# A change to a kernel

A Trainium2 kernel in raw Bass. Each change is traced through the code before it is run; then its result is given, and at the end why.

## The inputs

From the reference program:

~~~python
D_MODEL = 1024
BATCH = 1
SEQ = 512
DEPTH = 1
CONV_CH = D_MODEL
CONV_WIDTH = 31
N_HEADS = 16
HEAD_DIM = 64
ATTN_DIM = N_HEADS * HEAD_DIM
DILATION_GROUPS = ((128, 1), (512, 4), (2048, 16))
ATTN_BLOCK = 128
D_FF = 2816
FFN_CONV_WIDTH = 3
EPS = 1e-6
SPLITS = (2 * CONV_CH, 2 * CONV_CH + ATTN_DIM, 2 * CONV_CH + 2 * ATTN_DIM, 2 * CONV_CH + 3 * ATTN_DIM)
IN_COLS = 2 * CONV_CH + 3 * ATTN_DIM + 2 * D_MODEL
DEPTH_2 = 2
CHUNK = 64
Q_BLOCK = 128
N_MIXERS = 3
HEAD_DIM_2 = D_MODEL // N_HEADS
INNER = N_HEADS * HEAD_DIM_2
IDX_HEADS = 8
IDX_DIM = 64
TOPK_MAX = 256
DIFF_HEADS = N_HEADS // 2
DIFF_DIM = HEAD_DIM_2
ROPE_THETA = 10000.0
LN_EPS = 1e-5
RMS_EPS = 1e-5
ALPHA = (2.0 * DEPTH_2) ** 0.25
BETA = (8.0 * DEPTH_2) ** -0.25
A_IN = 4 * INNER + IDX_HEADS * IDX_DIM + IDX_HEADS + IDX_DIM
B_IN = 4 * INNER
C_IN = 4 * INNER
_drawn_inputs = setup_inputs
def setup_inputs(seed=0):
    out = dict(first_inputs(seed))
    for name, value in second_inputs(seed + 1).items():
        if name != "x":
            out[name + "_2"] = value
    return out
def setup_inputs(seed=0):
    import zlib
    import numpy as np
    out = dict(_drawn_inputs(seed))
    spreads = {}
    factors = {'gate_b': 8.0, 'conv_b': 3.847, 'q_norm_g': 3.914, 'k_norm_g': 3.407, 'ffn_conv_b': 3.867}
    for name, (base, spread) in spreads.items():
        noise = np.random.default_rng([zlib.crc32(name.encode()), seed]).standard_normal(out[name].shape)
        drawn = base * np.exp(spread * noise) if base else spread * noise
        out[name] = __import__('jax').numpy.asarray(drawn.astype(out[name].dtype))
    for name, factor in factors.items():
        out[name] = (out[name] * factor).astype(out[name].dtype)
    return out
~~~

## The kernel

This version passes the check below. Parts that the changes do not touch are left out, as marked.

~~~python
from contextlib import ExitStack
import concourse.bass as bass
import numpy as np
from concourse import mybir
F32 = mybir.dt.float32
F32R = mybir.dt.float32r
ALU = mybir.AluOpType
ACT = mybir.ActivationFunctionType
AX = mybir.AxisListType
P = 128
SEQ = 512
TT = SEQ // P
D = 1024
KT = D // P
HEADS = 16
HD = 64
PAIRS = HEADS // 2
CW = 31
# ... lines 19 to 29 left out
BIG = 1e30
MARK = -3e38
CREDIT = 8
SCORE_BANK, TURN_BANK, SLAB_BANK, OUT_BANK = ((0, 1), (2, 3)), (4, 5), 6, 7
CONV_STEPS = KT * CW
PHASES = [
    ("glu", 2 * KT), ("qkv", 20), ("early", 4), ("v_tail", 4), ("conv_out", 8), ("gates", 12), ("attn_out", 8), ("w_out", 8),
    ("up", 2 * FT), ("down", FT), ("idx", 5), ("q2", 8), ("kv2", 16), ("g2", 8), ("out_a", 8),
    ("qk_b", 2), ("v_b", 8), ("stick", 3 * PAIRS - 2), ("out_b", 8),
]
SLAB0, _n = {}, 0
for _name, _count in PHASES:
    SLAB0[_name] = _n
    _n += _count
SLABS = _n
SLAB_END = {name: SLAB0[name] + count for name, count in PHASES}
TILES = [
    ("glu", 16), ("qkv", 20), ("early", 4), ("v_tail", 4), ("conv_out", 8), ("gates", 12), ("attn_out", 8), ("w_out", 8),
    ("up", 2 * FT), ("down", 8), ("idx", 6), ("q2", 8), ("x_idx", 5), ("kv2", 16), ("g2", 8), ("out_a", 8),
    ("qk_b", 2), ("v_b", 8), ("stick", 3 * PAIRS - 2), ("out_b", 8),
]
TILE0, _n = {}, 8
for _name, _count in TILES:
    TILE0[_name] = _n
    _n += _count
PHASE_SLABS = dict(PHASES)
ACT_NEGATED = range(SLOTS, SLAB_END["early"])
X0, X_TURNS, X_FREE = {}, {}, {}
_hi = _turn = 0
for _name, _turned, _after in [("n1", 1, None), ("mix", 0, "gates"), ("n2", 1, "w_out"),
                               ("n3", 1, "up"), ("n4", 1, "g2")]:
    X0[_name], X_TURNS[_name] = _hi, _turn
    X_FREE[_name] = SLAB_END[_after] if _after else 0
    _hi += KT
    _turn += KT * _turned
A_EARLY, B_EARLY = 4, 2
A_FILL = 2 * [[2, 2, 0, 2], [2, 0, 2, 2], [0, 2, 2, 0]] + [[2, 2, 0, 2], [2, 0, 0, 0]] + [[4, 4]]
B_FILL = [[1, 1, 1, 1], [0, 1, 1, 1], [1, 0, 1, 1], [1, 1, 0, 1], [1, 1, 1, 0], [1, 1, 1, 1], [0, 0, 1, 0], [0, 1, 0, 0]] + [[2, 0]]
def quarters(fill, first):
    at, out = 4 * first, {}
    for i, row in enumerate(fill):
        for q, n in enumerate(row):
            out[i, q] = [((at + m) // 4, (at + m) % 4) for m in range(n)]
            at += n
    return out, at // 4
A_QUARTERS, A_SLABS = quarters(A_FILL, 0)
B_QUARTERS, B_SLABS = quarters(B_FILL, B_EARLY)
A_GATES = [(0, 0), (1, 4), (0, 1), (0, 2), (1, 5), (0, 3), (0, 4), (1, 6), (0, 5), (0, 6), (1, 7), (0, 7)]
assert A_SLABS == 16 - A_EARLY == len(A_GATES) and B_SLABS == 8
def slabs_done(table, i, q):
    return [n for n, part in table[i, q] if part == 3]
PROB_AT = [0, P, 3 * P, 6 * P]
PT_BLOCKS = 13
MB_AT = {1: 0, 2: 256, 3: 640}
MB_W = 1152
# ... lines 85 to 91 stand in the diff
def columns(widths):
    at, out = 0, {}
    for name, w in widths.items():
        out[name] = slice(at, at + w)
        at += w
    return out, at
C_AT, C_W = columns(CONSTS)
S_AT, S_W = columns(SMALL)
def program(nc, x, wstream, consts, small, lnv, out):
    with ExitStack() as ctx:
        def fixed(name, shape, dt=F32):
            return ctx.enter_context(nc.sbuf_tensor(name, shape, dt))
        sems = {}
        def sem(name):
            if name not in sems:
                sems[name] = ctx.enter_context(nc.semaphore(name))
            return sems[name]
        PSUM = ctx.enter_context(nc.psum_tensor("PSUM", [P, 8, SEQ], F32))
        W_HI = fixed("W_HI", [P, SLOTS, SLAB], F32R)
        W_LO = fixed("W_LO", [P, SLOTS, SLAB], F32R)
        X_HI = fixed("X_HI", [P, KT, SEQ], F32R)
        X_LO = fixed("X_LO", [P, KT, SEQ], F32R)
        GATE_A = fixed("GATE_A", [P, KT, SEQ])
        GATE_B = fixed("GATE_B", [P, KT, SEQ])
        CONST = fixed("CONST", [P, C_W])
        SMALLS = fixed("SMALLS", [P, S_W])
        zero = fixed("zero", [P, 1])
        eps = fixed("eps", [P, 1])
        warm = fixed("warm", [P, 1])
        half_gate_b = fixed("half_gate_b", [P, 2 * KT])
        row_ms = fixed("row_sums", [P, 2 * TT])
        qscale = fixed("qscale", [P, 1])
        X_SCALED = GATE_B[:, :, :].rearrange("p k s -> p (k s)").rearrange("p (t d) -> p t d", t=TT)
        RESIDUAL = GATE_B[:, :, :].rearrange("p k s -> p (k s)").rearrange("p (t d) -> p t d", t=TT)
        X_TOKENS = GATE_A[:, :, :].rearrange("p k s -> p (k s)").rearrange("p (t d) -> p t d", t=TT)
        scope = ExitStack()
        def tmp(name, shape, dt=F32):
            return scope.enter_context(nc.sbuf_tensor(name, shape, dt))
        with nc.sbuf_tensor("O_HI", [P, TT, D], F32R) as O_HI:
            with nc.sbuf_tensor("O_LO", [P, TT, D], F32R) as O_LO:
                pass
# ... lines 133 to 139 stand in the diff
        conv = scope.enter_context(ExitStack())
        with nc.sbuf_tensor("CONV_IN", [P, KT, SEQ + CW - 1], F32) as CONV_IN:
            pass
        CONV_LO = conv.enter_context(nc.sbuf_tensor("CONV_LO", [P, KT, SEQ], F32R))
        conv.enter_context(nc.sbuf_tensor("pad", [P, KT, CW - 1], F32))
        CONV = conv.enter_context(nc.sbuf_tensor("CONV", [P, KT, SEQ], F32))
        CONV_ROOT = conv.enter_context(nc.sbuf_tensor("CONV_ROOT", [P, 2, SEQ], F32))
        head_ms = conv.enter_context(nc.sbuf_tensor("head_ms", [P, 2 * TT, HEADS], F32))
        QK_SQ = conv.enter_context(nc.sbuf_tensor("QK_SQ", [P, 2, D], F32))
        CONV_HI = conv.enter_context(nc.sbuf_tensor("CONV_HI", [P, KT, SEQ], F32R))
        CONV_SQ = CONV_IN[:, :, 0:SEQ]
        conv.close()
        att = scope.enter_context(ExitStack())
        def attention_buffer(name, shape, dt=F32):
            return att.enter_context(nc.sbuf_tensor(name, shape, dt))
        QK_HI = attention_buffer("QK_HI", [P, 2, 2, SEQ], F32R)
        QK_LO = attention_buffer("QK_LO", [P, 2, 2, SEQ], F32R)
        V_HI = attention_buffer("V_HI", [P, TT, 2, P], F32R)
        V_LO = attention_buffer("V_LO", [P, TT, 2, P], F32R)
        PROBS = attention_buffer("PROBS", [P, 2, 10 * P])
        PT_HI = attention_buffer("PT_HI", [P, 2, PT_BLOCKS, P], F32R)
        PT_LO = attention_buffer("PT_LO", [P, 2, PT_BLOCKS, P], F32R)
        soft_stats = attention_buffer("soft_stats", [P, 3, TT, 2])
        INVERSE = attention_buffer("INVERSE", [P, SEQ])
        GATE_TANH = attention_buffer("GATE_TANH", [P, 1, SEQ])
        att.close()
        ix = scope.enter_context(ExitStack())
        def index_buffer(name, shape, dt=F32):
            return ix.enter_context(nc.sbuf_tensor(name, shape, dt))
        INDEX_Q = index_buffer("INDEX_Q", [P, TT, SEQ])
        INDEX_KW = index_buffer("INDEX_KW", [P, TT, IH + HD])
        INDEX_KW_T = index_buffer("INDEX_KW_T", [P, SEQ])
        INDEX_K = index_buffer("INDEX_K", [P, TT, P])
        INDEX_Q_T = index_buffer("INDEX_Q_T", [P, TT, SEQ])
        INDEX_K_T = index_buffer("INDEX_K_T", [P, SEQ])
        INDEX_RELU = index_buffer("INDEX_RELU", [P, 4, SEQ])
        ROPE_COS = index_buffer("ROPE_COS", [P, 2, D])
        ROPE_SIN = index_buffer("ROPE_SIN", [P, 2, D])
        INDEX_W = index_buffer("INDEX_W", [P, TT, IH])
        LARGEST = index_buffer("LARGEST", [P, 4, 8])
        ix.close()
        stick = scope.enter_context(ExitStack())
        def stick_buffer(name, shape, dt=F32):
            return stick.enter_context(nc.sbuf_tensor(name, shape, dt))
        STICK_QK_HI = stick_buffer("STICK_QK_HI", [P, 2, 2, SEQ], F32R)
        STICK_QK_LO = stick_buffer("STICK_QK_LO", [P, 2, 2, SEQ], F32R)
        STICK_V_HI = stick_buffer("STICK_V_HI", [P, TT, 2, P], F32R)
        STICK_V_LO = stick_buffer("STICK_V_LO", [P, TT, 2, P], F32R)
        TAKEN = stick_buffer("TAKEN", [P, 2, 10 * P])
        REST_ODD = stick_buffer("REST_ODD", [P, 2, SEQ])
        with nc.sbuf_tensor("NORM_GAINS", [P, 2, D], F32) as NORM_GAINS:
            pass
# ... lines 192 to 198 left out
        FFN_HI = ffn.enter_context(nc.sbuf_tensor("FFN_HI", [P, FT, SEQ], F32R))
        FFN_LO = ffn.enter_context(nc.sbuf_tensor("FFN_LO", [P, FT, SEQ], F32R))
# ... lines 201 to 218 left out
        def o_part(k):
            return slice(k * P, (k + 1) * P)
# ... lines 221 to 225 left out
        def cst(name):
            return CONST[:, C_AT[name]]
        def sml(name):
            return SMALLS[:, S_AT[name]]
        ident = cst("ident")
# ... lines 231 to 247 left out
        def _(sp):
# ... lines 249 to 254 left out
            for t in range(TT):
                parts = 2 if t == TT - 1 else 1
                for n in range(parts):
                    c = slice(n * D // parts, (n + 1) * D // parts)
# ... lines 259 to 282 left out
        def _(pe):
# ... lines 284 to 289 left out
            def transpose_x(name, src, ready):
                for t in range(TT):
                    pe.wait_ge(*ready(t))
                    for k in range(KT):
                        mm = pe.transpose(PSUM[:, k, t * P:(t + 1) * P], src[:, t, k * P:(k + 1) * P], ident)
                        if t == TT - 1:
                            mm.then_inc(sem("x_turned"), 1)
            def turn_scaled(scaled, free):
                for c in range(2):
                    if c:
                        pe.wait_ge(tile_free, free)
                    for t in range(TT):
                        if c == 0:
                            pe.wait_ge(sem("x_scaled"), scaled + t + 1)
                        for k in range(4 * c, 4 * c + 4):
                            mm = pe.transpose(PSUM[:, k, t * P:(t + 1) * P], X_TOKENS[:, t, k * P:(k + 1) * P], ident)
# ... lines 306 to 309 left out
            def f_phase(name, ready, hi=lambda k: X_HI[:, k, :], lo=lambda k: X_LO[:, k, :], upper=0, wide=False):
                s0, t0 = SLAB0[name], TILE0[name]
                def turn(i, first):
                    for j in range(4):
                        s = (s0 + 4 * i + j) % SLOTS
                        slab_ready(s0 + 4 * i + j)
                        bank = j + 4 * (i % 2) * wide
# ... lines 317 to 320 left out
                        for k in range(KT):
                            w = slice(k * P, (k + 1) * P)
                            if first and j == 0:
                                ready(k)
                            mm = mm3(PSUM[:, bank, :], W_HI[:, s, w], W_LO[:, s, w], hi(k), lo(k),
                                     k == 0, k == KT - 1)
                        mm.then_inc(slab_done, 1)
                turn(0, True)
                for i in range(1, PHASE_SLABS[name] // 4):
                    turn(i, False)
            def t_half(bank, s0, kts, hi, lo, free, ready=None, tokens=None, aside=None, slabs=None):
                pe.wait_ge(tile_free, free)
                def products(n, t):
                    s = (s0 + n) % SLOTS
                    for kk in range(2):
# ... lines 336 to 338 left out
                        a, w = slice(t * P, (t + 1) * P), slice(kk * SEQ, (kk + 1) * SEQ)
                        lh, ll = (hi[:, t, o_part(k)], lo[:, t, o_part(k)]) if hi is O_HI else (hi[:, k, a], lo[:, k, a])
                        mm = mm3(PSUM[:, bank + t, :], lh, ll, W_HI[:, s, w], W_LO[:, s, w], k == 0, k == kts - 1)
                    return mm
                def slab(n):
                    s = (s0 + n) % SLOTS
                    slab_ready(s0 + n)
                    for kk in range(2):
# ... lines 347 to 349 left out
                        for t in range(TT):
                            a, w = slice(t * P, (t + 1) * P), slice(kk * SEQ, (kk + 1) * SEQ)
                            lh, ll = (hi[:, t, o_part(k)], lo[:, t, o_part(k)]) if hi is O_HI else (hi[:, k, a], lo[:, k, a])
                            mm = mm3(PSUM[:, bank + t, :], lh, ll, W_HI[:, s, w], W_LO[:, s, w], k == 0, k == kts - 1)
# ... lines 354 to 378 left out
            def slab_quarter(n, part, s0, bank, free):
# ... lines 380 to 383 left out
                for k in range(2 * part, 2 * part + 2):
                    w = slice(k * P, (k + 1) * P)
                    mm = mm3(PSUM[:, bank, :], W_HI[:, s, w], W_LO[:, s, w], X_HI[:, k, :], X_LO[:, k, :],
# ... lines 387 to 389 left out
            def softmax_attention(a, name, table, early):
# ... lines 391 to 394 left out
                def turn_qk(i):
                    for j in range(2):
# ... lines 397 to 399 left out
                        for t in range(TT):
                            mm = pe.transpose(PSUM[:, TURN_BANK[j], t * P:(t + 1) * P], QKV[:, j, t, o_part(i)], ident)
                        mm.then_inc(sem(f"{a}_turned"), 1)
                def scores(i, q):
                    par, n, c = i % 2, (q + 1) * P, slice(q * P, (q + 1) * P)
# ... lines 405 to 407 left out
                    for part in range(3):
                        l, r = (QK_LO if part == 2 else QK_HI), (QK_LO if part == 1 else QK_HI)
                        for h in range(2):
                            d = slice(h * HD, (h + 1) * HD)
                            mm = pe.matmul(PSUM[:, SCORE_BANK[q % 2][h], 0:n], l[d, par, 0, c], r[d, par, 1, 0:n],
                                           start=part == 0, stop=part == 2)
                    mm.then_inc(sem(f"{a}_scores"), 1)
                def turn_p(i, q):
                    after(pe, f"{a}_exp", 8 * i + 2 * q + 2)
                    for h in range(2):
                        bank = TURN_BANK[q if q < 2 else h]
# ... lines 419 to 427 left out
                        at = h * (q + 1) * P if q < 2 else 0
                        for kb in range(q + 1):
                            k = PROB_AT[q] + kb * P
                            mm = pe.transpose(PSUM[:, bank, at + kb * P:at + (kb + 1) * P], PROBS[:, h, k:k + P], ident)
                        if q > 1 or h == 1:
                            mm.then_inc(sem(f"{a}_pturned"), 1)
                def turn_inverse(i):
# ... lines 435 to 438 left out
                    for q in range(TT):
                        mm = pe.transpose(PSUM[:, OUT_BANK, q * P:(q + 1) * P], INVERSE[:, o_part(q)], ident)
                    mm.then_inc(sem(f"{a}_iturned"), 1)
                def values(i):
# ... lines 443 to 445 left out
                    for h in range(2):
                        for kb in range(TT):
                            r = slice(4 * kb, 3 * kb + 4)
                            mm = mm3(PSUM[:, OUT_BANK, kb * P:], V_HI[:, kb, h, :], V_LO[:, kb, h, :],
                                     PT_HI[:, h, r, :].rearrange("p b q -> p (b q)"),
                                     PT_LO[:, h, r, :].rearrange("p b q -> p (b q)"),
                                     h == 0 and kb == 0, h == 1 and kb == TT - 1)
                    mm.then_inc(sem(f"{a}_pv"), 1)
                for n in range(early):
                    for part in range(4):
                        slab_quarter(n, part, s0, (SLAB_BANK, OUT_BANK)[n], t0)
                if a == "a":
                    pe.wait_ge(sem("q_normal"), 8)
                else:
                    pe.wait_ge(sem("rope_step"), 4 * 16)
                turn_qk(0)
                for i in range(PAIRS):
                    scores(i, 0)
                    if i:
                        turn_p(i - 1, 2)
                    fill(i, 0)
                    scores(i, 1)
                    if i:
                        turn_p(i - 1, 3)
                        turn_inverse(i - 1)
                    fill(i, 1)
                    scores(i, 2)
                    fill(i, 2)
                    if i < PAIRS - 1:
                        turn_qk(i + 1)
                    if i:
                        values(i - 1)
                    scores(i, 3)
                    turn_p(i, 0)
                    turn_p(i, 1)
                    fill(i, 3)
                turn_p(PAIRS - 1, 2)
                fill(PAIRS, 0)
                turn_p(PAIRS - 1, 3)
                turn_inverse(PAIRS - 1)
                fill(PAIRS, 1)
                values(PAIRS - 1)
            def stick_attention():
                s0, t0 = SLAB0["stick"], TILE0["stick"]
                def fill(i, q):
                    for n, part in STICK_QUARTERS[i, q]:
                        slab_quarter(n, part, s0, SLAB_BANK, t0 + n if n else t0 - 4)
                def scores(i, q):
                    par, n, c = i % 2, (q + 1) * P, slice(q * P, (q + 1) * P)
                    if q == 0:
                        after(pe, "c_qk_lo", 2 * i + 2)
                    after(pe, "c_taken", 4 * i + q - 1)
                    for part in range(3):
                        l, r = (STICK_QK_LO if part == 2 else STICK_QK_HI), (STICK_QK_LO if part == 1 else STICK_QK_HI)
                        for h in range(2):
# ... lines 501 to 509 stand in the diff
                    after(pe, "c_wt_lo", 4 * i + (0, 0, 2, 3)[q])
                    for h in range(2):
                        bank, at = (TURN_BANK[q], h * (q + 1) * P) if q < 2 else (TURN_BANK[h], 0)
                        for kb in range(q + 1):
                            k = PROB_AT[q] + kb * P
                            mm = pe.transpose(PSUM[:, bank, at + kb * P:at + (kb + 1) * P], TAKEN[:, h, k:k + P], ident)
                    mm.then_inc(sem("c_wturned"), 1)
                def values(i):
                    after(pe, "c_wt_lo", 4 * i + 4)
                    after(pe, "c_v_lo", i + 1)
                    after(pe, "c_o", i)
                    for h in range(2):
                        for kb in range(TT):
                            r = slice(4 * kb, 3 * kb + 4)
                            mm = mm3(PSUM[:, OUT_BANK, kb * P:], STICK_V_HI[:, kb, h, :], STICK_V_LO[:, kb, h, :],
                                     WT_HI[:, h, r, :].rearrange("p b q -> p (b q)"),
                                     WT_LO[:, h, r, :].rearrange("p b q -> p (b q)"),
                                     h == 0 and kb == 0, h == 1 and kb == TT - 1)
                    mm.then_inc(sem("c_pv"), 1)
                fill(0, 0)
                pe.wait_ge(tile_free, t0)
                for i in range(PAIRS):
                    scores(i, 0)
                    if i:
                        turn_w(i - 1, 2)
                        fill(i, 0)
                    scores(i, 1)
                    if i:
                        turn_w(i - 1, 3)
                    fill(i, 1)
                    scores(i, 2)
                    fill(i, 2)
                    if i:
                        values(i - 1)
                    turn_w(i, 0)
                    turn_w(i, 1)
                    scores(i, 3)
                    fill(i, 3)
                turn_w(PAIRS - 1, 2)
                s0, t0 = SLAB0["out_b"], TILE0["out_b"]
                def ready(k):
                    pe.wait_ge(sem("c_ol"), k + 1)
                pe.wait_ge(sem("c_taken"), 4 * PAIRS)
                t_half(0, s0, KT, O_HI, O_LO, t0 - 1, ready, slabs=(0,))
                turn_w(PAIRS - 1, 3)
                t_half(0, s0, KT, O_HI, O_LO, t0 - 1, ready, slabs=(1,))
                values(PAIRS - 1)
                t_half(0, s0, KT, O_HI, O_LO, t0 - 1, ready, slabs=(2, 3))
                t_half(4, s0 + KT // 2, KT, O_HI, O_LO, t0, tokens="out_b_token")
            pe.wait_ge(const_in, 32)
            transpose_x("n1", X_SCALED, lambda t: (sem("x_scaled"), t + 1))
# ... lines 561 to 568 left out
            pe.matmul(PSUM[:, 0, :], cst("ones"), CONV_SQ[:, 0, :], start=True, stop=True).then_inc(sem("conv_ms"), 1)
# ... lines 570 to 579 left out
            def turn_residual(ks, bank, ready):
                pe.wait_ge(tile_free, ready)
                for t in range(TT):
                    for k in ks:
                        mm = pe.transpose(PSUM[:, bank + k - ks[0], t * P:(t + 1) * P], RESIDUAL[:, t, k * P:(k + 1) * P], ident)
# ... lines 585 to 591 left out
            s, n = (s0 + 4) % SLOTS, IH + HD
            slab_ready(s0 + 4)
            for k in range(KT):
                w = slice(k * n, (k + 1) * n)
# ... lines 596 to 601 left out
            for t in range(TT):
                mm = pe.transpose(PSUM[:, 1, t * n:(t + 1) * n], INDEX_KW_T[0:n, t * P:(t + 1) * P],
                                  CONST[0:n, C_AT["ident"].start:C_AT["ident"].start + n])
# ... lines 605 to 608 left out
            for k in range(TT + 1):
                for t in range(TT):
                    src = INDEX_Q[:, t, k * P:(k + 1) * P] if k < TT else INDEX_K[:, t, :]
                    mm = pe.transpose(PSUM[:, k, t * P:(t + 1) * P], src, ident)
# ... lines 613 to 615 left out
            for u in range(3 * IH):
                qb, h = u // IH + 1, u % IH
                r = slice(h % 2 * HD, h % 2 * HD + HD)
# ... lines 619 to 627 left out
            for j in range(2):
                s = (SLAB0["qk_b"] + j) % SLOTS
                slab_ready(SLAB0["qk_b"] + j)
                for k in range(KT):
                    w = slice(k * P, (k + 1) * P)
# ... lines 633 to 640 left out
            pe.wait_ge(sem("c_tables"), 2)
            stick_attention()
        @block.scalar
        def _(act):
# ... lines 645 to 660 left out
            def copy_tokens(name, j0, turns=None, first_bank=0):
                s0 = SLAB0[name]
                turns = turns or PHASE_SLABS[name] // 8
                for i in range(0, turns):
                    for c in range(2):
                        act.wait_ge(slab_done, s0 + 8 * i + 4 * c + 4)
                        for t in range(TT):
                            dst = QKV[:, bass.ds(i + j0, 1), t, c * SEQ:(c + 1) * SEQ]
                            bank = (first_bank + 4 * c) % 8 + t
                            act.activation(dst, PSUM[:, bank:bank + 1, :], ACT.Copy).then_inc(tile_free, 1)
            def attention(a, sq, sk, name, table, early):
# ... lines 672 to 678 left out
                def v_hi(i):
                    after(act, f"{a}_pv", i)
                    for h in range(2):
                        d = slice(h * HD, (h + 1) * HD)
                        act.activation(V_HI[:, :, h, d], QKV[:, 2, :, i * P + h * HD:i * P + (h + 1) * HD], ACT.Copy)\
# ... lines 684 to 689 left out
                def pt_hi(i, q, h=None):
# ... lines 691 to 693 left out
                    if h is None:
                        dst, src = pt_block(PT_HI, slice(0, 2), q), \
# ... lines 696 to 699 left out
                def spread(i):
                    after(act, f"{a}_inv", i + 1)
                    after(act, f"{a}_o", i)
                    act.activation(INVERSE[:, :].rearrange("p (n d) -> p n d", d=HD),
                                   dup(soft_stats[:, 2, :, :].rearrange("p q h -> p (q h)"), HD), ACT.Copy)\
# ... lines 705 to 712 left out
                def gate(n):
                    act.wait_ge(slab_done, s0 + n + 1)
                    if a == "a":
                        half, tile = A_GATES[n]
                        if half:
# ... lines 718 to 723 left out
                    else:
                        after(act, "b_gated", n)
                        bank = OUT_BANK if early and n == 1 else SLAB_BANK
                        act.activation(GATE_TANH[:, 0, :], PSUM[:, bank, :], ACT.Tanh, scale=0.5).then_inc(sem("b_gate"), 1)
# ... lines 728 to 730 left out
                for buf in (V_HI, V_LO):
                    for h in range(2):
                        d = slice((1 - h) * HD, (2 - h) * HD)
                        act.activation(buf[:, :, h, d], zero[:, 0:1].unsqueeze(2).to_broadcast([P, TT, HD]), ACT.Copy)\
# ... lines 735 to 884 left out
            act.activation(INDEX_KW_T[0:IH + HD, :], PSUM[0:IH + HD, 0, :], ACT.Copy).then_inc(tile_free, 1)
            act.wait_ge(sem("i_kw"), 1)
            act.activation(INDEX_KW[:, :, :], PSUM[:, 1, 0:TT * (IH + HD)].rearrange("p (t n) -> p t n", t=TT),
# ... lines 888 to 894 left out
            for u in range(3 * IH):
# ... lines 896 to 898 left out
                act.activation(INDEX_RELU[:, u % 4, 0:n], PSUM[:, u % 4, 0:n], ACT.Relu, scale=HD ** -0.5)\
# ... lines 900 to 902 left out
            attention("b", -(HD ** -0.5), 1.0, "g2", B_QUARTERS, B_EARLY)
# ... lines 904 to 911 left out
            def stick_qk_hi(i, j, slab, bank):
                act.wait_ge(slab_done, slab + 1)
                after(act, "c_scores", 4 * i - 4)
                act.activation(STICK_QK_HI[:, i % 2, j, :], PSUM[:, bank, :], ACT.Copy, scale=(HD ** -0.5, 1.0)[j])\
# ... lines 916 to 918 left out
            for buf in (STICK_V_HI, STICK_V_LO):
                for h in range(2):
                    d = slice((1 - h) * HD, (2 - h) * HD)
                    act.activation(buf[:, :, h, d], zero[:, 0:1].unsqueeze(2).to_broadcast([P, TT, HD]), ACT.Copy)\
# ... lines 923 to 926 left out
            def taken(i, q):
                u, n, at = 4 * i + q, (q + 1) * P, PROB_AT[q]
                z = PSUM[:, SCORE_BANK[q % 2][0]:SCORE_BANK[q % 2][1] + 1, 0:n]
# ... lines 930 to 933 left out
                act.activation(TAKEN[:, :, at:at + n], z, ACT.Sigmoid).then_inc(sem("c_taken"), 1)
# ... lines 935 to 938 left out
            def stick_v_hi(i):
                after(act, "c_pv", i)
                for h in range(2):
                    d = slice(h * HD, (h + 1) * HD)
                    act.activation(STICK_V_HI[:, :, h, d], QKV[:, 2, :, i * P + h * HD:i * P + (h + 1) * HD], ACT.Copy)\
# ... lines 944 to 980 left out
        def _(dve):
# ... lines 982 to 1003 left out
            def add_residual(name, c, t, first_bank=0):
                token_done(name, c, t)
                r = RESIDUAL[:, t, c * SEQ:(c + 1) * SEQ]
                bank = (first_bank + 4 * c) % 8 + t
                dve.tensor_tensor(r, PSUM[:, bank, :], r, ALU.add).then_inc(tile_free, 1)
            def attention(a, sq, sk, bias, name, table, early):
                t0 = TILE0[name]
                def head_bias(i):
                    after(dve, "a_biased", 8 * i)
                    for h in range(2):
                        dve.scalar_tensor_tensor(HEAD_BIAS[:, h, :], cst("dist"), cst("slopes")[:, 2 * i + h:2 * i + h + 1],
                                                 cst("nlnw"), ALU.mult, ALU.add).then_inc(sem("a_hb"), 1)
# ... lines 1016 to 1021 left out
                def v_lo(i):
                    if i == 0:
                        after(dve, f"{a}_v_zero", 4)
                    for h in range(2):
                        d = slice(h * HD, (h + 1) * HD)
                        after(dve, f"{a}_v_hi", 2 * i + h + 1)
                        ins = dve.tensor_tensor(V_LO[:, :, h, d], QKV[:, 2, :, i * P + h * HD:i * P + (h + 1) * HD],
# ... lines 1029 to 1034 left out
                def biased(i, q):
# ... lines 1036 to 1038 left out
                    for h in range(2):
                        if a == "a" and q == 0:
                            after(dve, "a_hb", 2 * i + h + 1)
                        dve.tensor_tensor_reduce(PROBS[:, h, PROB_AT[q]:PROB_AT[q] + n], PSUM[:, SCORE_BANK[q % 2][h], 0:n],
                                                 bias(q, h), 1.0, 3e38, ALU.add, ALU.min,
                                                 soft_stats[:, 0, q, h:h + 1]).then_inc(sem(f"{a}_biased"), 1)
                def pt_lo(i, q, h=None):
                    after(dve, f"{a}_pt_hi", pt_count(i, q, 1 if h is None else h))
                    n = (q + 1) * P
                    both = slice(0, 2) if h is None else h
# ... lines 1049 to 1054 left out
                def gate(n):
                    if a == "a":
                        half, tile = A_GATES[n]
                        if half:
# ... lines 1059 to 1062 left out
                    else:
                        after(dve, "b_gate", n + 1)
                        bank = OUT_BANK if early and n == 1 else SLAB_BANK
                        dve.scalar_tensor_tensor(GATE_A[:, n, :], GATE_TANH[:, 0, :], 1.0, PSUM[:, bank, :], ALU.add, ALU.mult)\
# ... lines 1067 to 1138 left out
            def rope(src, heads, cos, sin, n):
                a = ROPE_COS[:, n % 2, 0:heads * HD].rearrange("p (h e) -> p h e", e=32)
                b = ROPE_SIN[:, n % 2, 0:heads * HD].rearrange("p (h e) -> p h e", e=32)
# ... lines 1142 to 1144 left out
                def half(x, j):
# ... lines 1146 to 1152 left out
                dve.tensor_tensor(half(v, 0), half(a, 0), half(b, 1), ALU.subtract).then_inc(step, 1)
                return dve.tensor_tensor(half(v, 1), half(a, 1), half(b, 0), ALU.add)
# ... lines 1155 to 1174 left out
            def deviation_bias(nth, t, parts=1):
                dve.wait_ge(sem("gained"), TT * (nth - 1) + t + 1)
                for n in range(parts):
                    c = slice(n * D // parts, (n + 1) * D // parts)
# ... lines 1179 to 1216 left out
            def head_squares(j, tiles=range(TT)):
                dve.wait_ge(tile_free, TILE0["qkv"] + 8 * j + 8)
                for t in tiles:
# ... lines 1220 to 1225 left out
                    dve.tensor_reduce(head_ms[:, n, :], QK_SQ[:, n % 2, :].rearrange("p (h e) -> p h e", e=HD),
# ... lines 1227 to 1243 left out
            dve.tensor_scalar(head_ms[:, :, :], head_ms[:, :, :], 1.0 / HD, EPS, ALU.mult, ALU.add)\
                .then_inc(sem("q_ms"), 1)
            dve.tensor_scalar(st_q, sml("qg"), -(HD ** -0.5), None, ALU.mult).then_inc(sem("q_inv"), 1)
# ... lines 1247 to 1249 left out
            for j in range(2):
                for t in range(TT):
                    v = QKV[:, j, t, :].rearrange("p (h e) -> p h e", e=HD)
                    dve.tensor_tensor(v, v, dup(head_ms[:, j * TT + t, :], HD), ALU.mult).then_inc(sem("q_normal"), 1)
# ... lines 1254 to 1313 left out
            def trig(name, t):
                return cst(name).rearrange("p (t e) -> p t e", e=32)[:, t, :]
# ... lines 1316 to 1324 left out
            dve.tensor_copy(INDEX_K[:, :, 0:HD], INDEX_KW[:, :, IH:]).then_inc(sem("ki_half"), 1)
            dve.tensor_copy(INDEX_K[:, :, HD:P], INDEX_KW[:, :, IH:]).then_inc(sem("ki_half"), 1)
# ... lines 1327 to 1331 left out
            for qb in range(1, 4):
                a = MB_AT[qb] + qb * P
                dve.tensor_scalar(MASK[:, a:a + P], cst("chunk"), -1.0, None, ALU.mult).then_inc(sem("i_w"), 1)
# ... lines 1335 to 1342 left out
                                         ALU.add).then_inc(sem("i_acc"), 1)
            need(dve, "i_acc", 3 * IH)
            top = sem("top")
            for n in range(TOPK // 8):
                for qb in range(1, 4):
                    acc = MASK[:, MB_AT[qb]:MB_AT[qb] + (qb + 1) * P]
                    if n:
                        dve.wait_ge(top, 6 * n - 3 + qb)
                    dve.max(LARGEST[:, qb, :], acc).then_inc(top, 1)
                for qb in range(1, 4):
                    acc = MASK[:, MB_AT[qb]:MB_AT[qb] + (qb + 1) * P]
                    dve.wait_ge(top, 6 * n + qb)
                    dve.match_replace(out=acc, in_to_replace=LARGEST[:, qb, :], in_values=acc, imm_value=MARK)\
                        .then_inc(top, 1)
            dve.wait_ge(top, 6 * (TOPK // 8))
            dve.tensor_scalar(MASK[:, :], MASK[:, :], MARK, BIG, ALU.not_equal, ALU.mult).then_inc(sem("masked"), 1)
            dve.wait_ge(tile_free, TILE0["kv2"] + 8)
            for j in range(2):
                for t in range(TT):
                    rope(QKV[:, j, t, :], HEADS, trig("cos", t), trig("sin", t), 8 + 4 * j + t)\
                        .then_inc(sem("rope_step"), 1)
            dve.wait_ge(sem("rope_step"), 4 * 16)
            dve.wait_ge(sem("masked"), 1)
            def chosen(q, h):
                return MASK[:, MB_AT[q]:MB_AT[q] + (q + 1) * P] if q else cst("chunk")
            attention("b", -(HD ** -0.5), 1.0, chosen, "g2", B_QUARTERS, B_EARLY)
            def scaled(t):
                inverse_deviation(1, t)
                dve.tensor_scalar(X_TOKENS[:, t, :], RESIDUAL[:, t, :], mean_var[:, t, 0:1], mean_var[:, t, 1:2],
                                  ALU.subtract, ALU.mult).then_inc(sem("x_scaled"), 1)
            for t in range(TT):
                layer_part("out_a", 1, 0, t)
            for t in range(TT):
                layer_part("out_a", 1, 1, t)
                layer_variance(1, t)
                if t:
                    scaled(t - 1)
            scaled(TT - 1)
            for k in range(KT):
                dve.wait_ge(sem("x_gained"), k + 1)
                lo_sbuf(O_T[:, k, :], "n4", k)
            for t in range(TT):
                centred_gain(1, t)
            for t in range(TT):
                deviation_bias(1, t)
            def stick_qk_lo(i, j, bank):
                after(dve, "c_qk_hi", 2 * i + j + 1)
                dve.scalar_tensor_tensor(STICK_QK_LO[:, i % 2, j, :], PSUM[:, bank, :], (HD ** -0.5, 1.0)[j],
                                         STICK_QK_HI[:, i % 2, j, :].bitcast(F32), ALU.mult, ALU.subtract)\
                    .then_inc(sem("c_qk_lo"), 1)
                after(dve, "c_qk_lo", 2 * i + j + 1)
                dve.sem_inc(tile_free, 1)
# ... lines 1395 to 1401 stand in the diff
                after(dve, "c_left", u + 1)
                for h in range(2):
                    dve.tensor_tensor_scan(r[:, h, n - 1::-1], r[:, h, n - 1::-1], zero[:, 0:1].to_broadcast([P, n]), 1.0,
                                           ALU.mult, ALU.add).then_inc(sem("c_rest"), 1)
                after(dve, "c_rest", 2 * u + 2)
                after(dve, "c_taken", u + 1)
                w = TAKEN[:, :, at:at + n - 1]
                dve.tensor_tensor(w, w, r[:, :, 1:n], ALU.mult).then_inc(sem("c_weights"), 1)
            def wt_lo(i, q):
                after(dve, "c_wt_hi", 4 * i + q + 1)
                dve.tensor_tensor(wt_block(WT_LO, q), wt_turned(q), wt_block(WT_HI, q).bitcast(F32), ALU.subtract)\
                    .then_inc(sem("c_wt_lo"), 1)
            def stick_v_lo(i):
                if i == 0:
                    after(dve, "c_v_zero", 4)
                for h in range(2):
                    d = slice(h * HD, (h + 1) * HD)
                    after(dve, "c_v_hi", 2 * i + h + 1)
                    ins = dve.tensor_tensor(STICK_V_LO[:, :, h, d], QKV[:, 2, :, i * P + h * HD:i * P + (h + 1) * HD],
                                            STICK_V_HI[:, :, h, d].bitcast(F32), ALU.subtract)
                ins.then_inc(sem("c_v_lo"), 1)
            def slabs(i, q):
                for n in slabs_done(STICK_QUARTERS, i, q):
                    pair, kind = (n // 3, n % 3) if n < 3 * PAIRS - 3 else (PAIRS - 1, 2)
                    if kind < 2:
                        stick_qk_lo(pair + 1, kind, SLAB_BANK)
                    else:
                        after(dve, "c_gate", pair + 1)
                        g = GATE_A[:, pair, :]
                        dve.tensor_tensor(g, PSUM[:, SLAB_BANK, :], g, ALU.mult).then_inc(sem("c_gated"), 1)
                        after(dve, "c_gated", pair + 1)
                        dve.sem_inc(tile_free, 1)
            def stick_output(i):
                after(dve, "c_pv", i + 1)
                after(dve, "c_gated", i + 1)
                dve.tensor_tensor(QKV[:, 1, :, o_part(i)], PSUM[:, OUT_BANK, :].rearrange("p (t q) -> p t q", q=P),
                                  GATE_A[:, i, :].rearrange("p (t q) -> p t q", q=P), ALU.mult).then_inc(sem("c_o"), 1)
            def stick_out_lo(i):
                after(dve, "c_oh", i + 1)
                dve.tensor_tensor(O_LO[:, :, o_part(i)], QKV[:, 1, :, o_part(i)], O_HI[:, :, o_part(i)].bitcast(F32),
                                  ALU.subtract).then_inc(sem("c_ol"), 1)
            slabs(0, 0)
            for i in range(PAIRS):
                weights(i, 0)
                if i:
                    wt_lo(i - 1, 2)
                    slabs(i, 0)
                weights(i, 1)
                if i:
                    stick_v_lo(i - 1)
                    wt_lo(i - 1, 3)
                slabs(i, 1)
                weights(i, 2)
                slabs(i, 2)
                if i:
                    stick_output(i - 1)
                wt_lo(i, 0)
                wt_lo(i, 1)
                weights(i, 3)
                if i:
                    stick_out_lo(i - 1)
                slabs(i, 3)
            stick_v_lo(PAIRS - 1)
            wt_lo(PAIRS - 1, 2)
            wt_lo(PAIRS - 1, 3)
            stick_output(PAIRS - 1)
            stick_out_lo(PAIRS - 1)
            for t in range(TT):
                layer_part("out_b", 2, 0, t)
            for t in range(TT):
                layer_part("out_b", 2, 1, t)
                layer_variance(2, t)
                centred_gain(2, t)
                inverse_deviation(2, t)
                deviation_bias(2, t, 2 if t == TT - 1 else 1)
def constants():
    p, s = np.arange(P)[:, None], np.arange(SEQ)[None, :]
    dist = (3 * P + p - s).astype(np.float64)
    count = (dist >= 0) * ((dist <= 128) * 1.0 + (dist % 4 == 0) + (dist % 16 == 0))
    valid = count > 0
    c = {
        "ident": np.eye(P), "ones": np.ones((P, P)),
        "dist": np.where(valid, dist, 0.0),
# ... lines 1485 to 1491 stand in the diff
    for name, f in (("cos", np.cos), ("sin", np.sin)):
        c[name] = f(ang).astype(np.float32).reshape(TT, P, 32).transpose(1, 0, 2).reshape(P, TT * 32)
    return np.concatenate([np.asarray(c[n], np.float32) for n in CONSTS], axis=1)
def f_slabs(w):
    return w.reshape(KT, P, -1, P).transpose(2, 1, 0, 3).reshape(-1, P, SLAB)
def t_slabs(w, n=SEQ):
    kts = w.shape[0] // P
    return w.reshape(kts // 2, 2, P, -1, n).transpose(3, 0, 2, 1, 4).reshape(-1, P, 2 * n)
def alternate(a, b):
    return np.stack([a, b], axis=1).reshape(-1, *a.shape[1:])
def weight_stream(i):
    w_in, wa, wb, up = i["w_in"][0], i["w_in_a_2"][0], i["w_in_b_2"][0], i["w_up"][0]
    f = f_slabs
    rest = wa[:, 4608:4680].reshape(KT, P, 72).transpose(1, 0, 2).reshape(1, P, KT * 72)
    q, k, g = f(wb[:, 0:D]), f(wb[:, D:2 * D]), f(wb[:, 3 * D:4 * D])
    stick = np.stack([q[1:], k[1:], g[:-1]], axis=1).reshape(-1, P, SLAB)
    qkv, gates = t_slabs(w_in[:, 2 * D:5 * D]), (f(w_in[:, 5 * D:6 * D]), f(w_in[:, 6 * D:7 * D]))
    parts = [
        alternate(f(w_in[:, D:2 * D]), f(w_in[:, 0:D])),
        qkv[:20], gates[1][:A_EARLY], qkv[20:], f(i["w_conv_out"][0]),
        np.stack([gates[half][tile] for half, tile in A_GATES]), f(i["w_attn_out"][0]), t_slabs(i["w_out"][0]),
        alternate(f(up[:, FF:]), f(up[:, :FF])), t_slabs(i["w_down"][0]),
        t_slabs(wa[:, 4096:4608]), np.pad(rest, ((0, 0), (0, 0), (0, SLAB - KT * 72))),
        t_slabs(wa[:, 0:D]), t_slabs(wa[:, D:3 * D]), f(wa[:, 3 * D:4 * D]), t_slabs(i["w_out_a_2"][0]),
        q[:1], k[:1], t_slabs(wb[:, 2 * D:3 * D]), stick, g[-1:],
        t_slabs(i["w_out_b_2"][0]),
    ]
    assert sum(len(x) for x in parts) == SLABS
    return np.concatenate(parts)
def small_inputs(i):
    def cols(v):
        return v.reshape(-1, P).T
    def taps(w):
        return w.reshape(w.shape[0], -1, P).transpose(2, 1, 0).reshape(P, -1)
    def pairs(a):
        return np.stack([a[..., FF:].reshape(-1, FT, P), a[..., :FF].reshape(-1, FT, P)], axis=2)\
            .reshape(-1, 2 * FT * P)
    s = dict(ln_g=cols(i["ln_g_2"][0]), ln_b=cols(i["ln_b_2"][0]), g1=cols(i["norm1_g"][0]), gate_b=cols(i["gate_b"][0]), conv_b=cols(i["conv_b"][0]),
             conv_g=cols(i["conv_norm_g"][0]), qg=np.tile(i["q_norm_g"][0], 2)[:, None],
             kg=np.tile(i["k_norm_g"][0], 2)[:, None], g2=cols(i["norm2_g"][0]), conv_w=taps(i["conv_w"][0]),
             fw=taps(pairs(i["ffn_conv_w"][0])), fb=cols(pairs(i["ffn_conv_b"][0])[0]))
    return np.concatenate([s[n] for n in SMALL], axis=1)
def kernel(**inputs):
    import concourse.bacc as bacc
    from concourse.bass_utils import run_bass_kernel_spmd
    i = {k: np.asarray(v) for k, v in inputs.items()}
    arrays = arrays_of(i)
    nc = bacc.Bacc("TRN2", target_bir_lowering=False, num_devices=1, dynamic_dma_scratch_size=1024)
    args = [nc.dram_tensor(n, a.shape, F32, kind="ExternalInput").ap() for n, a in arrays.items()]
    args.append(nc.dram_tensor("out", (SEQ, D), F32, kind="ExternalOutput").ap())
    program(nc, *args)
    r = run_bass_kernel_spmd(nc, [arrays], core_ids=[0])
    return r.results[0]["out"].reshape(1, SEQ, D)
def arrays_of(i):
    return dict(x=np.ascontiguousarray(i["x"][0]), wstream=np.ascontiguousarray(weight_stream(i)),
                consts=np.ascontiguousarray(constants()), small=np.ascontiguousarray(small_inputs(i)),
                lnv=np.ascontiguousarray(np.stack([i["ln_g_2"], i["ln_b_2"]])))
~~~

## The check

Each version is built for the chip and then run in the instruction-level simulator with its race detector on. The run must end, and the outputs must be finite and agree with the reference within bounds. A version can fail by a data race, a semaphore race, a deadlock, NaN or inf, wrong values, a read of memory that it has not written, or a refusal by the build. The simulator fills memory that was never written with NaN and refuses most reads of bytes that still belong to an earlier tile. The race detector takes semaphore waits and drains, with what follows from them, as order. Queue order serves between TensorE's matmuls and transposes, except in the row-tile case below; on another engine it does not order a compute instruction's write after an earlier compute instruction's read, whatever the distance. It also counts as data races, when nothing orders them, two engines on one PSUM bank and 32-partition quadrant, reads included; two matmuls from different row tiles of one tiling mode into one bank and quadrant; and two Pool instructions in which different Q7 cores both read or both write the same 16 partitions, the cores being counted from each operand's start partition. A wait on an engine's compute instruction covers its earlier compute instructions. Most reads of SBUF or PSUM bytes last written under another tensor's name are refused, padding included.

## Change 1, to the kernel above

~~~diff
--- before.py
+++ after.py
@@ -85,7 +85,7 @@
 STICK_FILL = 6 * [[4, 4, 0, 4]] + [[4, 4, 0, 0], [4, 2, 0, 2]]
 STICK_QUARTERS, STICK_SLABS = quarters(STICK_FILL, 0)
 assert STICK_SLABS == 3 * PAIRS - 2
-CONSTS = dict(ident=P, ones=P, dist=SEQ, nlnw=SEQ, slopes=HEADS, chunk=P, nbig=P,
+CONSTS = dict(ident=P, ones=P, dist=SEQ, nlnw=SEQ, slopes=HEADS, chunk=P, nbig=2 * P,
               cos=TT * 32, sin=TT * 32)
 SMALL = dict(ln_g=KT, ln_b=KT, g1=KT, gate_b=2 * KT, conv_b=KT, conv_g=KT, qg=1, kg=1, g2=KT, conv_w=KT * CW,
              fw=2 * FT * FCW, fb=2 * FT)
@@ -133,7 +133,7 @@
         QKV = tmp("QKV", [P, 3, TT, D])
         with nc.sbuf_tensor("HEAD_BIAS", [P, 2, SEQ], F32) as HEAD_BIAS:
             pass
-        with nc.sbuf_tensor("TRIANGLE", [P, 2, P], F32R) as TRIANGLE:
+        with nc.sbuf_tensor("TRIANGLE", [P, 3, P], F32R) as TRIANGLE:
             with nc.sbuf_tensor("REST_EVEN", [P, 2, 3 * P], F32) as REST_EVEN:
                 pass
         MASK = tmp("MASK", [P, MB_W])
@@ -501,9 +501,11 @@
                             d = slice(h * HD, (h + 1) * HD)
                             pe.matmul(PSUM[:, SCORE_BANK[q % 2][h], 0:n], l[d, par, 0, c], r[d, par, 1, 0:n],
                                       start=part == 0, stop=False, skip_group_check=True)
-                    for h in range(2):
-                        mm = pe.matmul(PSUM[:, SCORE_BANK[q % 2][h], q * P:n], TRIANGLE[:, 1, :], TRIANGLE[:, 0, :],
-                                       start=False, stop=True, skip_group_check=True)
+                    for half in range(2):
+                        for h in range(2):
+                            d, at = slice(h * HD, (h + 1) * HD), q * P + half * HD
+                            mm = pe.matmul(PSUM[:, SCORE_BANK[q % 2][h], at:at + HD], TRIANGLE[d, 1 + half, :], TRIANGLE[d, 0, d],
+                                           start=False, stop=half == 1, skip_group_check=True)
                     mm.then_inc(sem("c_scores"), 1)
                 def turn_w(i, q):
                     after(pe, "c_weights", 4 * i + q + 1)
@@ -1395,7 +1397,7 @@
             for j in range(2):
                 stick_qk_lo(0, j, j)
             dve.tensor_copy(TRIANGLE[:, 0, :], ident).then_inc(sem("c_tables"), 1)
-            dve.tensor_copy(TRIANGLE[:, 1, :], cst("nbig")).then_inc(sem("c_tables"), 1)
+            dve.tensor_copy(TRIANGLE[:, 1:3, :], cst("nbig").rearrange("p (h q) -> p h q", h=2)).then_inc(sem("c_tables"), 1)
             def weights(i, q):
                 u, n, at = 4 * i + q, (q + 1) * P, PROB_AT[q]
                 r = rest(q)
@@ -1485,7 +1487,7 @@
         "nlnw": np.where(valid, -np.log(np.maximum(count, 1)), BIG),
         "slopes": np.broadcast_to(2.0 ** (-8.0 * np.arange(1, HEADS + 1) / HEADS), (P, HEADS)),
         "chunk": np.where((p // CHUNK) < (s[:, :P] // CHUNK), BIG, 0.0),
-        "nbig": np.where(p < s[:, :P], 0.0, -BIG),
+        "nbig": np.concatenate([np.where(p % HD + half * HD < s[:, :P], 0.0, -BIG) for half in range(2)], axis=1),
     }
     inv = (1.0 / (np.float32(10000.0) ** (np.arange(0, HD, 2, dtype=np.float32) / np.float32(HD)))).astype(np.float32)
     ang = np.arange(SEQ, dtype=np.float32)[:, None] * inv[None, :]
~~~

### Trace

1. The hunks, in order.
- `CONSTS`: `nbig` widens from 128 to 256 columns. `cos`, `sin` and `C_W` move by 128 columns.
- `TRIANGLE` grows from `[P, 2, P]` to `[P, 3, P]` F32R. `REST_EVEN`, allocated inside it, starts 512 bytes later.
- PE `scores` of `stick_attention`: two mask matmuls of K=128, N=128 become four of K=64, M=128, N=64, into `SCORE_BANK[q % 2][h]`. `c_scores` is incremented by the last one.
- DVE: the second `c_tables` copy writes `TRIANGLE[:, 1:3, :]`.
- `constants()`: `nbig` is built in two halves.

2. Constants. `columns(CONSTS)` recomputes the slices, and `constants()` concatenates in `CONSTS` order, so `cst("cos")` follows its data. The DMA of `consts` is left out. `CONST` grows by 512 bytes a partition. The SBUF total cannot be formed, because `SLOTS`, `SLAB` and several buffers are left out.

3. Values. Before: `out[m, j] = sum_k nbig[k, m] * ident[k, j] = nbig[j, m]`, which is 0 where j < m and -BIG elsewhere.
After: `out[m, j] = sum over k in d of TRIANGLE[k, 1+half, m] * ident[k, h*64 + j]`, which picks k = h*64 + j. The table entry is 0 where `k % 64 + half*64 < m`, that is `j + half*64 < m`. The output column is `q*P + half*64 + j`.
- h=0, half=0, j=5, m=6: 5 < 6 gives 0. The old value at column 5 is 0.
- h=1, half=1, j=0, m=64: k=64, 0+64 < 64 is false, giving -BIG. The old value at column 64 is -BIG.
- h=1, half=1, j=63, m=127: 127 < 127 is false, giving -BIG, as before.
The mask values are the same.

4. Accumulation bits. For i=0, q=0 the banks are 0 and 1 and n=128. For q=3 the banks are 2 and 3, n=512, and the mask columns are 384:448 and 448:512. The score matmul with `start=part == 0` writes columns 0:n on all 128 partitions. The Trainium skill, "PSUM — Partial Sum Buffer", states that a matmul without the first flag adds where the bit is set, and that the last flag has no effect on hardware. Each mask matmul has `start=False` and lands inside 0:n, so it adds. Half 0 carries `stop=False` and half 1 `stop=True`, one closing matmul per bank.

5. Row tiles within a bank. Can two matmuls from different row tiles meet in one bank? The PE sequence for one `scores(i, q)` is:
- parts 0 to 2: rows 0:64 into bank `[0]`, rows 64:128 into bank `[1]`, alternating;
- half 0: `TRIANGLE[0:64, 1]` into bank `[0]`, `TRIANGLE[64:128, 1]` into bank `[1]`;
- half 1: the same rows with `TRIANGLE[., 2]`.
`d` follows h, and so does the bank. Banks 0 and 2 receive only row tile 0, banks 1 and 3 only row tile 64, for every q and i. Both operands start at the same partition, 0 or 64, which the Trainium skill, "TensorE: Matmul & The Clock Gate", lists as legal tile positions. It also states that matmuls complete in program order, so the increment on the last matmul covers the four.

6. Neighbours on PE. After `scores(i, 0)` come `turn_w` transposes into banks 4 and 5 and `fill` into bank 6. `values` writes bank 7. All are full-row instructions in other banks. `scores(i, 2)` reuses banks 0 and 1 behind `after(pe, "c_taken", 4*i + q - 1)`: for i=0, q=2 the value 1, the sigmoid of q=0. After the last pair, `t_half(0, ...)` writes banks 0 to 3 behind `pe.wait_ge(sem("c_taken"), 4 * PAIRS)`, that is 32. No new pair of row tiles shares a bank.

7. Semaphore counts. `c_scores` still gains 1 per `scores` call, 32 in all. `c_tables` still gains 2, and `pe.wait_ge(sem("c_tables"), 2)` stands before `stick_attention()`. The reads of `TRIANGLE[d, 1+half]` and `TRIANGLE[d, 0, d]` come after both copies, which write all 1536 bytes under that name. The copy's shapes agree, `[128, 2, 128]` on both sides.

8. Aliasing. `TRIANGLE` and `REST_EVEN` are freed at once, so their bytes are shared with later allocations. Offsets are counted from the end of `QKV`.
- `HEAD_BIAS`: 0 to 4096.
- `TRIANGLE`: 0 to 1024 before, 0 to 1536 after.
- `REST_EVEN` (2 × 384 × 4 = 3072 bytes): 1024 to 4096 before, 1536 to 4608 after.
- `MASK` (1152 × 4): 0 to 4608.
- Scoped buffers begin at 4608, the first stick buffer being `STICK_QK_HI`.
Does `REST_EVEN` now run into `STICK_QK_HI`, which is live in the same phase? Its end is 1536 + 3072 = 4608, exactly the end of `MASK`. The two touch and do not overlap. This reading assumes stack allocation, which the scoped `with ... pass` pattern relies on. All sizes are multiples of 512 bytes, so alignment adds no padding.

9. New write-after-read pairs on the `MASK` bytes. The second copy now also covers bytes 1024 to 1536, which is `MASK` columns 256:384, part of the q=2 block. `REST_EVEN` now also covers 4096 to 4608, columns 1024:1152, the end of the q=3 block. `MASK` is last read by DVE in `biased` of attention "b". Queue order on DVE does not order the copy after that read, so a semaphore chain is needed.
- `turn_p(7, q)` waits `after(pe, f"{a}_exp", 8*i + 2*q + 2)`. The exp step reads what `biased` writes into `PROBS` and `soft_stats`; its wait lines are left out.
- PE runs `turn_p(7, 3)` before the `qk_b` slabs.
- DVE's `stick_qk_lo(0, j, j)` waits on `c_qk_hi`, and `stick_qk_hi` waits `act.wait_ge(slab_done, slab + 1)` on those slabs.
A wait on a PE instruction covers its earlier ones, and `biased(7, 3)` is the last `MASK` read for every block. The chain that orders the copy therefore covers all of `MASK`, not only its first 1024 bytes.

10. The writer of `REST_EVEN` (`c_left`) is left out. It works from scores that exist only after `c_tables` reaches 2, so it lies further down the same chain. `weights` reads `rest(q)` after `after(dve, "c_left", u + 1)`, under the same name as before. For q=2, n=384 fills the buffer to byte 4608 and stops there.

11. Operand legality. The new matmuls take F32R slices from 64 partitions, as the score matmuls beside them do, but with 64 moving columns and an output at a multiple of 256 bytes inside the bank. The output is fp32 in one bank. The Trainium skill does not say whether F32R limits the moving width. An F32 to F32R `tensor_copy` on DVE between SBUF tensors has aligned 4-byte elements.

12. Weighing. No fault follows from the printed lines. The riskiest new access is the row-tiled mask matmul, closed by `d` and `SCORE_BANK[q % 2][h]` both following h. Next is the moved `REST_EVEN`, closed by `MB_W = 1152`, which ends `MASK` at byte 4608. Two points stay open: the 512 extra bytes of `CONST` against a total that cannot be formed, and the builder's view of a 64-column F32R matmul. Either would be a refusal at build. The forecast is that the version passes.

Verdict before the run: it passes the check (chance of passing: 82 in 100).

### Result

The version passed the check. It also gave the right result on a Trainium2 chip.

## Why change 1 passed

A near version failed with a data race:

~~~text
PsumBankConflict: PSUM bank conflict (core 0): PE WRITE(PSUM) and the earlier PE WRITE(PSUM) both use PSUM bank 1, partitions 0-31, and nothing orders them: the earlier instruction is PE instruction #6313 and engine PE is only synchronized with PE instructions through #6281. PSUM collision: two Tensor Engine matmuls from different row tiles (stationary operands at SBUF partitions 64 and 0, tiling mode 64x128) write the same PSUM bank quadrant (partitions 0-127 and 0-127) without ordering. The PE array runs different row tiles of one tiling mode concurrently; on trn2 this is NRT error 1004 (PSUM_COLLISION) at 4 or more fp32 columns per matmul and silently wrong sums at 1-2 columns.
[cut]
~~~

From that version to this one:

~~~diff
--- before.py
+++ after.py
@@ -86,5 +86,5 @@
 STICK_QUARTERS, STICK_SLABS = quarters(STICK_FILL, 0)
 assert STICK_SLABS == 3 * PAIRS - 2
-CONSTS = dict(ident=P, ones=P, dist=SEQ, nlnw=SEQ, slopes=HEADS, chunk=P, nbig=P,
+CONSTS = dict(ident=P, ones=P, dist=SEQ, nlnw=SEQ, slopes=HEADS, chunk=P, nbig=2 * P,
               cos=TT * 32, sin=TT * 32)
 SMALL = dict(ln_g=KT, ln_b=KT, g1=KT, gate_b=2 * KT, conv_b=KT, conv_g=KT, qg=1, kg=1, g2=KT, conv_w=KT * CW,
@@ -134,5 +134,5 @@
         with nc.sbuf_tensor("HEAD_BIAS", [P, 2, SEQ], F32) as HEAD_BIAS:
             pass
-        with nc.sbuf_tensor("TRIANGLE", [P, 2, P], F32R) as TRIANGLE:
+        with nc.sbuf_tensor("TRIANGLE", [P, 3, P], F32R) as TRIANGLE:
             with nc.sbuf_tensor("REST_EVEN", [P, 2, 3 * P], F32) as REST_EVEN:
                 pass
@@ -502,9 +502,9 @@
                             pe.matmul(PSUM[:, SCORE_BANK[q % 2][h], 0:n], l[d, par, 0, c], r[d, par, 1, 0:n],
                                       start=part == 0, stop=False, skip_group_check=True)
-                    for turn in range(2):
-                        for half in range(2):
-                            d, bank = slice(half * HD, (half + 1) * HD), SCORE_BANK[q % 2][half ^ turn]
-                            mm = pe.matmul(PSUM[:, bank, q * P + half * HD:q * P + (half + 1) * HD], TRIANGLE[d, 1, :],
-                                           TRIANGLE[d, 0, d], start=False, stop=turn == 1, skip_group_check=True)
+                    for half in range(2):
+                        for h in range(2):
+                            d, at = slice(h * HD, (h + 1) * HD), q * P + half * HD
+                            mm = pe.matmul(PSUM[:, SCORE_BANK[q % 2][h], at:at + HD], TRIANGLE[d, 1 + half, :], TRIANGLE[d, 0, d],
+                                           start=False, stop=half == 1, skip_group_check=True)
                     mm.then_inc(sem("c_scores"), 1)
                 def turn_w(i, q):
@@ -1398,5 +1398,5 @@
                 stick_qk_lo(0, j, j)
             dve.tensor_copy(TRIANGLE[:, 0, :], ident).then_inc(sem("c_tables"), 1)
-            dve.tensor_copy(TRIANGLE[:, 1, :], cst("nbig")).then_inc(sem("c_tables"), 1)
+            dve.tensor_copy(TRIANGLE[:, 1:3, :], cst("nbig").rearrange("p (h q) -> p h q", h=2)).then_inc(sem("c_tables"), 1)
             def weights(i, q):
                 u, n, at = 4 * i + q, (q + 1) * P, PROB_AT[q]
@@ -1488,5 +1488,5 @@
         "slopes": np.broadcast_to(2.0 ** (-8.0 * np.arange(1, HEADS + 1) / HEADS), (P, HEADS)),
         "chunk": np.where((p // CHUNK) < (s[:, :P] // CHUNK), BIG, 0.0),
-        "nbig": np.where(p < s[:, :P], 0.0, -BIG),
+        "nbig": np.concatenate([np.where(p % HD + half * HD < s[:, :P], 0.0, -BIG) for half in range(2)], axis=1),
     }
     inv = (1.0 / (np.float32(10000.0) ** (np.arange(0, HD, 2, dtype=np.float32) / np.float32(HD)))).astype(np.float32)
~~~

The split turns each mask matmul into K=64 pieces, so every piece belongs to a row tile, fixed by the start partition of `d`. The deciding rule is in the Trainium skill, "PSUM — Partial Sum Buffer": different row tiles may not write one bank and quadrant at the same time, and software must order them. The message states the same. In the passing version `d = slice(h * HD, (h + 1) * HD)` and `SCORE_BANK[q % 2][h]` both follow h, so the score and mask matmuls give banks 0 and 2 rows 0:64 only and banks 1 and 3 rows 64:128 only. The widened `nbig`, read as `TRIANGLE[d, 1 + half, :]`, makes that possible: each partition half holds both halves of the mask.

The near version took `d` from `half` and the bank from `half ^ turn`. At turn=1, half=0 the operand `TRIANGLE[0:64, 1, :]` writes bank 1 for q=0. That bank has just been written from rows 64:128, by the h=1 scores and by turn=0, half=1, with no wait between. The message names bank 1 and stationary partitions 64 and 0. The earlier instruction #6313 is likely the turn=0, half=1 matmul. The near version on a chip: not run.

The trace in hindsight. The forecast was right. Step 5 decided it: row tile and bank both follow h. One sentence of step 9 is wrong as worded: `biased(7, 3)` reads only the q=3 block, columns 640:1152 of `MASK`, while the q=1 and q=2 blocks are last read in `biased(7, 1)` and `biased(7, 2)`. Those reads come earlier, so the conclusion of the step stands. Steps 8 to 10 rested on an assumed stack allocation and on left-out lines (the exp waits, the `c_left` writer); `REST_EVEN` ending at 1536 + 3072 = 4608 recounts correctly. The result settles both doubts of step 12: the build accepted the 512 extra bytes of `CONST` and the 64-column F32R matmul, and the chip run gave the right result.

To carry over. When a K=128 matmul is split into K=64 pieces, list for each PSUM bank and 32-partition quadrant the start partitions of the stationary operands of one tiling mode that write it with no wait or explicit drain between; each bank and quadrant must see a single row tile there, the neighbouring K=64 matmuls included.
